# A change to a kernel

A Trainium2 kernel in raw Bass. Each change is traced through the code before it is run; then its result is given, and at the end why.

## The inputs

From the reference program:

~~~python
D_MODEL = 1024
BATCH = 1
SEQ = 256
DEPTH = 2
GRID_W = 64
CTX_LEN = 256
BLOCK = 128
EPS = 1e-6
ROPE_THETA = 10000.0
A_HEADS = 8
A_KV_HEADS = 2
A_HEAD_DIM = 128
A_Q = A_HEADS * A_HEAD_DIM
A_KV = A_KV_HEADS * A_HEAD_DIM
B_WIDTH = 512
B_CONV = 31
EVEN_IN = A_Q + 2 * A_KV + 2 * B_WIDTH
EVEN_OUT = A_Q + B_WIDTH
C_HEADS = 16
C_KV_HEADS = 2
C_HEAD_DIM = 64
C_WINDOW = 128
C_Q = C_HEADS * C_HEAD_DIM
C_KV = C_KV_HEADS * C_HEAD_DIM
D_INNER = 1024
D_HEAD_DIM = 64
D_HEADS = D_INNER // D_HEAD_DIM
D_STATE = 128
D_GROUPS = 2
D_CONV = 5
D_CHUNK = 128
D_XBC = D_INNER + 2 * D_GROUPS * D_STATE
ODD_CTX_LO = C_Q
ODD_CTX_HI = C_Q + 2 * C_KV + D_XBC + 2 * D_HEADS
ODD_IN = ODD_CTX_HI + D_INNER
ODD_OUT = C_Q + D_INNER
FFN_HIDDEN = -(-8 * D_MODEL // (3 * 256)) * 256
kernel_name = 'hybrid_prefix_diffusion_trunk'
~~~

The reference program's inputs, by name, type and shape:

~~~text
x: float32 [1, 256, 1024]
c: float32 [1, 1024]
ctx: float32 [1, 256, 1024]
c_ctx: float32 [1024]
mod_w: float32 [2, 1024, 6144]
mod_b: float32 [2, 6144]
norm1_g: float32 [2, 1024]
norm2_g: float32 [2, 1024]
ffn_w_in: float32 [2, 1024, 5632]
ffn_w_out: float32 [2, 2816, 1024]
ev_w_in: float32 [1, 1024, 2560]
ev_w_out: float32 [1, 1536, 1024]
ev_q_g: float32 [1, 128]
ev_k_g: float32 [1, 128]
ev_dw_w: float32 [1, 31, 512]
ev_dw_b: float32 [1, 512]
ev_cn_g: float32 [1, 512]
ev_cn_b: float32 [1, 512]
od_w_in: float32 [1, 1024, 3872]
od_w_out: float32 [1, 2048, 1024]
od_q_g: float32 [1, 64]
od_k_g: float32 [1, 64]
od_sink: float32 [1, 16]
od_conv_w: float32 [1, 5, 1536]
od_conv_b: float32 [1, 1536]
od_dt_bias: float32 [1, 2, 16]
od_A_log: float32 [1, 2, 16]
od_D: float32 [1, 16]
od_gnorm_g: float32 [1, 1024]
~~~

## The kernel

This version passes the check below. Parts that the changes do not touch are left out, as marked.

~~~python
import math
from contextlib import ExitStack
import numpy as np
import concourse.bass as bass
from concourse import mybir
F32 = mybir.dt.float32
F32R = mybir.dt.float32r
BF16 = mybir.dt.bfloat16
ALU = mybir.AluOpType
ACT = mybir.ActivationFunctionType
AX = mybir.AxisListType
P = 128
D = 1024
KD = D // P
LAT = 256
CTX = 256
T = LAT + CTX
TT = T // P
LT = LAT // P
DEPTH = 2
# ... lines 21 to 32 left out
BC = 256
RAW_SLOTS = 4
# ... lines 35 to 92 left out
DWB, CNG, CNB, CVB, GNG, CVEC, AQG, AKG, CQG, CKG, CVW = 128, 132, 136, 140, 152, 160, 176, 177, 178, 179, 180
DWW = 240
VEC_N = 364
SH1, SC1, G1, SH2, SC2, G2 = 0, 8, 16, 24, 32, 40
class Chain:
    def __init__(self, eng, sem):
        self.eng, self.sem, self.n = eng, sem, 0
    def mark(self, ins):
        ins.then_inc(self.sem, 1)
        self.n += 1
        return self.n
    def need(self, count):
        self.eng.wait_ge(self.sem, count)
# ... lines 106 to 109 left out
def build_trunk(nc, a, out):
    with ExitStack() as ctx:
# ... lines 112 to 130 left out
        Hhi = view("Hhi", [KD, T], r_h, F32R)
        Hlo = view("Hlo", [KD, T], r_h + KD * T * 4, F32R)
# ... lines 133 to 136 left out
        raw = view("raw", [RAW_SLOTS, 2048], r_raw)
        w_hi = view("w_hi", [2, 2048], r_split, F32R)
        w_lo = view("w_lo", [2, 2048], r_split + 16384, F32R)
        const = view("const", [CONST_N], r_const)
        modc = view("modc", [512], region(2048))
        vec = view("vec", [VEC_N], region(VEC_N * 4))
        cvec = view("cvec", [KD, 32], region(1024))
        mod = view("mod", [DEPTH, 48, 2], region(768))
        gain = view("gain", [4, KD, 2], region(256))
# ... lines 146 to 148 left out
        sm, smC = view("sm", [3, 8], r_sm), view("smC", [3, 8, 2], r_sm)
# ... lines 150 to 152 left out
        epsc = view("epsc", [1], region(32))
# ... lines 154 to 156 left out
        vrow = view("vrow", [3, P], r_big)
        x_rms = view("x_rms", [KD, T], r_h + KD * T * 4)
        n_h = view("n_h", [4, T], r_misc)
# ... lines 160 to 167 left out
        ptap = view("ptap", [T], r_big + 20480)
# ... lines 169 to 218 left out
        def cst(name, lo=0, hi=None, p0=0, p1=P):
            s, n = CONST_COLS[name]
            return const[p0:p1, s + lo:s + (n if hi is None else hi)]
        acc = psum("acc", [P, 4, 512])
        pmod = psum("pmod", [P, 512])
        p5 = psum("p5", [P, 512])
        p67 = psum("p67", [P, 2, 512])
        p6, p7 = p67[:, 0, :], p67[:, 1, :]
# ... lines 227 to 229 left out
        S = {}
        def s(name):
            if name not in S:
                S[name] = sem(name)
            return S[name]
        raw_loaded = [s(f"raw_loaded{i}") for i in range(RAW_SLOTS)]
        hi_split, lo_split, block_done = s("hi_split"), s("lo_split"), s("block_done")
# ... lines 237 to 255 left out
        for n, (_, src, col) in enumerate(blocksA):
# ... lines 257 to 284 left out
        for n, (kind, src, col) in enumerate(blocksC):
# ... lines 286 to 299 left out
        w_raw = [r for r, i in enumerate(stream) if i[0] == "w"]
# ... lines 301 to 303 left out
        def raw_block(r, kt, cols=BC):
            return raw[:, r % RAW_SLOTS, 0:kt * cols].rearrange("p (k n) -> p k n", k=kt)
        def split_block(w, kt, cols=BC):
            return [x[:, w % 2, 0:kt * cols].rearrange("p (k n) -> p k n", k=kt) for x in (w_hi, w_lo)]
        block = ctx.enter_context(nc.Block())
        fold = lambda x: x.rearrange("l (f p) -> (l f) p", p=P)
        VECTORS = [
            (1, CVEC - 128, 8, fold(a["c"])), (1, CVEC - 120, 8, a["c_ctx"].rearrange("(f p) -> f p", p=P)),
# ... lines 312 to 318 left out
        def small_rows(eng, part):
            for slot, r0, n, src in VECTORS[part::2]:
                eng.dma_start(vrow[r0:r0 + n, slot, :], src).then_inc(s("small_loaded"), 16)
            r0, name = ((CQG, "od_q_g"), (CKG, "od_k_g"))[part]
            for half in range(2):
                eng.dma_start(vrow[r0 - 128:r0 - 127, 1, half * C_HD:(half + 1) * C_HD], a[name])\
# ... lines 325 to 334 stand in the diff
                last = r - RAW_SLOTS
                if last in m_index:
                    sp.wait_ge(mod_used, m_index[last] + 1)
                else:
                    sp.wait_ge(lo_split, w_index[last] + 1)
            def load(r):
                item = stream[r]
                free(r)
                if item[0] == "mod":
                    _, l, j, k = item
                    sp.dma_start(raw[:, r % RAW_SLOTS, :],
                                 a["mod_w"][l, k * P:(k + 1) * P, j * MOD_COLS:(j + 1) * MOD_COLS])\
                        .then_inc(raw_loaded[r % RAW_SLOTS], 16)
                else:
                    _, src, k0, kt, col, cols = item
                    sp.dma_start(raw_block(r, kt, cols), src[:, k0:k0 + kt, col:col + cols])\
                        .then_inc(raw_loaded[r % RAW_SLOTS], 16)
            def load_loop(r, w, times, where):
                with sp.Fori(0, times) as it:
                    for q in range(4):
                        sp.wait_ge(lo_split, at(w + q - RAW_SLOTS + 1, it, 4))
                        src, kt = where(q, it)
                        sp.dma_start(raw_block(r + q, kt), src).then_inc(raw_loaded[(r + q) % RAW_SLOTS], 16)
            def load_ffn(l):
                r, w = FF[l]
                for half, nt in enumerate(HALF):
                    t0 = sum(HALF[:half])
                    alone = 1 - half
                    if alone:
# ... lines 364 to 369 left out
                        if l == 0:
                            sp.wait_ge(mod_used, 4 * KD)
                            sp.wait_ge(lo_split, w)
# ... lines 373 to 389 left out
            for r in range(FF[0][0]):
                if r == KD + 2:
                    first = sum(CONST_COLS["spread"])
                    sp.dma_start(const[:, first:], a["const"][:, first:]).then_inc(s("tables_loaded"), 16)
# ... lines 394 to 405 left out
            for half in range(2):
                for c in range(LT):
                    sp.wait_ge(*((s("out_first"), c + 1) if half == 0 else (s(f"out_ready{c}"), 1)))
                    cols = slice(512 * half, 512 * half + 512)
                    sp.dma_start(out[0, c * P:(c + 1) * P, cols], otile[:, c, cols]).then_inc(s("out_stored"), 16)
            sp.wait_ge(s("out_stored"), 16 * 2 * LT)
        def splitters(eng, kind):
            def split(w, it=None):
                r = w_raw[w]
                kt, cols = (8, BC) if it is not None else (stream[r][3], stream[r][5])
                n = kt * cols
                if kind == "hi":
                    eng.wait_ge(raw_loaded[r % RAW_SLOTS], at(16 * (r // RAW_SLOTS + 1), it, 16))
                    if w >= 2:
                        eng.wait_ge(block_done, at(w - 1, it, 4))
                    nc.scalar.activation(w_hi[:, w % 2, 0:n], raw[:, r % RAW_SLOTS, 0:n], ACT.Copy).then_inc(hi_split, 1)
                else:
                    eng.wait_ge(hi_split, at(w + 1, it, 4))
                    nc.vector.tensor_tensor(w_lo[:, w % 2, 0:n], raw[:, r % RAW_SLOTS, 0:n],
                                            w_hi[:, w % 2, 0:n].bitcast(F32), ALU.subtract).then_inc(lo_split, 1)
# ... lines 426 to 446 left out
        for kind, _, _ in blocksA:
# ... lines 448 to 463 left out
        for kind, _, _ in blocksC:
            who = {"x": "act", "dt": "act", "kv": "act", "q": "act", "z": "act"}[kind]
            reads[who] += 1
            C_READS.append((who, reads[who]))
        after_C_in = dict(reads)
        reads["dve"] += 4
        ffn_reads()
        @block.gpsimd
# ... lines 472 to 485 stand in the diff
            pool.wait_ge(s("pads_C"), 2)
            for i in range(8, XBC_T):
                pool.wait_ge(read_act, C_READS[x_block(i // 2)][1])
                o, src = conv_C(i)
                z = ptapC[:, 0:2, :] if i < 10 else ptapC[:, 0, :]
                step(nc.gpsimd.tensor_scalar(o, src(0), cvw(0, i), vec[:, CVB + i:CVB + i + 1], ALU.mult, ALU.add))
                for tap in range(1, S_CONV):
                    step(nc.gpsimd.tensor_scalar(z, src(tap), cvw(tap, i), 0.0, ALU.mult, ALU.add))
                    ins = nc.gpsimd.tensor_tensor(o, o, z, ALU.add)
# ... lines 495 to 498 left out
            pool.wait_ge(block_done, C_OUT)
            pool.wait_ge(s("da_ready"), 1)
            for k, (b, c, d) in enumerate(SEG):
# ... lines 502 to 513 left out
        @block.scalar
        def _(act):
            step = Chain(act, s("act_step"))
            split = splitters(act, "hi")
            A = nc.scalar.activation
# ... lines 519 to 528 stand in the diff
                elif n:
                    act.wait_ge(read_dve, updates + f // 2 + 1)
                if f >= 2:
                    act.wait_ge(s("ss_mm"), KD * n + f - 1)
                A(n_sq[:, f % 2, 0:t], X[:, f, 0:t], ACT.Square).then_inc(s("sq_ready"), 1)
            for f in range(1, KD, 2):
                act.wait_ge(s("xT_done"), f + 1)
                A(X[:, f, :], acc[:, f % 4, :], ACT.Copy).then_inc(s("xT_act"), 1)
                act.wait_ge(s("xT_dve"), f // 2 + 1)
# ... lines 538 to 543 stand in the diff
                A(n_rt[0:used, :], p5[0:used, 0:P], ACT.Sqrt, scale=1.0 / D, bias=epsc[0:used, 0:1])\
                    .then_inc(s("rt_ready"), 1)
            def norm(n, t, block):
                root(n, t)
                split(block)
                l, sh = n // 2, (SH1, SH2)[n % 2]
                for f in range(KD):
                    act.wait_ge(s("h_ready"), KD * n + f + 1)
                    for v in range(t // LAT):
                        cols = slice(v * LAT, (v + 1) * LAT)
# ... lines 554 to 566 stand in the diff
                if kind == "g":
                    A(sgate[:, n:n + 2, :], acc[:, lo:lo + 2, :], ACT.Sigmoid).then_inc(read_act, 1)
                if kind in ("k", "q"):
                    if nk >= 2:
                        act.wait_ge(s("aux_done"), nk - 1)
                    if nk == 0:
                        act.wait_ge(s("h_lo"), KD)
                    step(A(sqA[:, nk % 2, :, :], acc[:, lo:lo + 2, :], ACT.Square))
                    g0 = AKG if kind == "k" else AQG
                    A(QK[:, 2 * nk:2 * nk + 2, :], acc[:, lo:lo + 2, :], ACT.Copy,
                      scale=vec[:, g0:g0 + 1]).then_inc(read_act, 1)
                    nk += 1
                if nk == 2 and kind == "q":
                    act.wait_ge(s("aux_done"), 1)
                    for h in range(A_KV):
                        A(krt[:, h, :], (p5, p7)[h][:, :], ACT.Sqrt, scale=1.0 / A_HD, bias=epsc[:, 0:1])\
                            .then_inc(s("krt_ready"), 1)
            act.wait_ge(s("qrow_T"), 1)
            A(qsc[:, :, :], p5[:, 0:64].rearrange("p (t h) -> p t h", t=TT), ACT.Sqrt, scale=1.0 / A_HD,
              bias=epsc[:, 0:1]).then_inc(s("qsc_root"), 1)
            def attention(layer, units, O_hi, tile_units, pr, prT, nk_of, qcol, at_end, sink=None, between=None):
                n0 = layer * 32
                def out_hi(tile):
                    act.wait_ge(s("pv_done"), n0 + tile_units * (tile + 1))
                    w = tile_units * P if layer == 0 else LAT
                    A(O_hi[:, tile, 0:w], po[tile % 2][:, 0:w], ACT.Copy).then_inc(s("o_hi"), 1)
                def exp(u):
# ... lines 594 to 598 left out
                    A(pr[:, u % 3, c0 * P:T], sbank[u % 3][:, c0 * P:T], ACT.Exp, scale=qcol(u),
                      bias=sm[:, u % 3, 1:2], accum_out=sm[:, u % 3, 2:3]).then_inc(s("exp_done"), 1)
                    if sink is not None:
                        A(sm[:, u % 3, 3:4], sink(u), ACT.Exp, bias=sm[:, u % 3, 1:2]).then_inc(s("sink_done"), 1)
# ... lines 603 to 613 left out
            def copy_T(u, n, nk_of, prT):
# ... lines 615 to 618 left out
                A(prT[:, u % 2, 0:w], acc[:, 2 + u % 2, 0:w], ACT.Copy).then_inc(s("pT_copied"), 1)
# ... lines 620 to 625 left out
            def conv_activation():
                split(A_OUT + 1)
                act.wait_ge(s("var_mm"), BT)
                A(l_rt[:, :], pmod[:, :], ACT.Sqrt, scale=1.0 / B_WIDTH, bias=epsc[:, 0:1]).then_inc(s("lrt_ready"), 1)
                for n, i in enumerate(CONV_ORDER):
# ... lines 631 to 634 left out
                    step(A(yz[:, i % 2, :], yc[:, i, :], ACT.Silu, scale=vec[:, CNG + i:CNG + i + 1],
                           bias=vec[:, CNB + i:CNB + i + 1]))
                    A(hid_hi[:, 8 + i, :], yz[:, i % 2, :], ACT.Copy).then_inc(s("mixA_hi"), 1)
# ... lines 638 to 651 left out
            def ffn(l, t):
                w = FF[l][1]
                for half, nt in enumerate(HALF):
                    def gate(w, q, it, pair, per):
                        split(w + q + 2, it)
                        act.wait_ge(block_done, at(w + q + 1, it, 4))
                        act.wait_ge(read_dve, at(FFN_READS[l][2 * half]["dve"] + pair, it, per))
                        A(f_gate[:, :, 0:t], acc[:, 0:2, 0:t], ACT.Silu).then_inc(read_act, 1)
                    def up(w, q, it, pair, per, hcol):
                        split(w + q + 2, it)
                        act.wait_ge(read_dve, at(FFN_READS[l][2 * half]["dve"] + pair + 1, it, per))
                        A(hcol, f_h[:, :, 0:t], ACT.Copy).then_inc(s("hid_hi_done"), 1)
# ... lines 664 to 688 left out
            def silu_xc(tiles_):
                for i in tiles_:
                    act.wait_ge(s("conv_C_dve") if i < 8 else s("conv_C_pool"), i + 1 if i < 8 else i - 7)
                    o = XC[:, i, :] if i < 10 else Cc[:, i - 10, :]
                    A(o, o, ACT.Silu).then_inc(s("xc_ready"), 1)
            def xs_copy(k):
                act.wait_ge(s("xsT_done"), k + 1)
                A(xs_half(k), XS_BANK[k][:, :].rearrange("p (b n) -> p b n", b=2), ACT.Copy).then_inc(s("xs_act"), 1)
            for n, (kind, _, _) in enumerate(blocksC):
                if n:
                    split(w + n + 1)
                lo = 2 * (n % 2)
# ... lines 701 to 717 left out
                act.wait_ge(block_done, w + n + 1)
                if kind == "x":
# ... lines 720 to 730 left out
                    else:
                        A(XB[:, 10:12, 0, 2:2 + LAT], acc[:, lo:lo + 2, 0:LAT], ACT.Copy).then_inc(read_act, 1)
                elif kind == "dt":
                    A(dtT[0:32, :], acc[0:32, lo, :], ACT.Copy).then_inc(read_act, 1)
                elif kind == "kv":
                    step(A(sqK, acc[:, lo, :].rearrange("p (s t) -> p s t", s=2), ACT.Square))
                    step(A(Kc[:, :], acc[:, lo, :], ACT.Copy, scale=vec[:, CKG:CKG + 1]))
                    A(vT[:, :], acc[:, lo + 1, :], ACT.Copy).then_inc(read_act, 1)
                elif kind == "q":
# ... lines 740 to 744 left out
                    if nq == 0:
# ... lines 746 to 749 left out
                        A(Vc[:, :, :], pmod[:, :].rearrange("p (t n) -> p t n", t=TT), ACT.Copy).then_inc(s("v_ready"), 1)
# ... lines 751 to 756 left out
                elif kind == "z":
                    f = 2 * (n - 12)
                    A(Z[:, f:f + 2, :], acc[:, lo:lo + 2, 0:LAT], ACT.Silu).then_inc(read_act, 1)
            for k in range(4):
                act.wait_ge(s("xw_used"), (2, 2, 5, 5)[k])
                A(state[:, k // 2 * 2, k % 2, :], stbank[k // 2 * 4 + k % 2], ACT.Copy).then_inc(s("state_act"), 1)
# ... lines 763 to 779 left out
            A(qsc[:, 0:LT, :], qsc[:, 0:LT, :], ACT.Sqrt, scale=1.0 / C_HD, bias=epsc[:, 0:1]).then_inc(s("qsc_root"), 1)
            act.wait_ge(s("ssy_mm"), KD)
            A(yrs[:, :], pmod[:, 0:LAT], ACT.Sqrt, scale=1.0 / S_INNER, bias=epsc[:, 0:1]).then_inc(s("yrt_ready"), 1)
            def gated_hi(p):
                if 1 <= p <= 4:
                    for f in (2 * p - 2, 2 * p - 1):
                        act.wait_ge(s("yn_C"), f + 1)
                        A(mixC_hi[:, 8 + f, :], yN[:, f, :], ACT.Copy).then_inc(s("mixC_hi_done"), 1)
            def exp_pair(p):
# ... lines 789 to 792 left out
                for e in range(2):
                    h = 2 * tile + e
                    A(probC[:, p % 3, e, :], acc[:, 2 * (p % 2) + e, :], ACT.Exp, scale=qsc[:, t, h:h + 1],
                      bias=smC[:, p % 3, 1, e:e + 1], accum_out=smC[:, p % 3, 2, e:e + 1]).then_inc(s("expC_done"), 1)
                act.wait_ge(s("skC_ready"), p + 1)
                A(smC[:, p % 3, 3, :], smC[:, p % 3, 7, :], ACT.Exp).then_inc(s("sinkC_done"), 1)
            def out_hi_C(tile):
                act.wait_ge(s("pvC_done"), 2 * tile + 2)
                A(mixC_hi[:, tile, :], p5[:, 0:LAT], ACT.Copy).then_inc(s("o_hi"), 1)
            exp_pair(0)
            for p in range(PAIRS):
# ... lines 804 to 808 left out
                A(probTC[:, p % 2, :, :], p67[:, :, :], ACT.Copy).then_inc(s("pTC_copied"), 1)
# ... lines 810 to 812 left out
            split(C_OUT + 1)
# ... lines 814 to 818 left out
            A(otile[:, 1, 512:1024], OUT_BANK[1][1][:, :], ACT.Copy).then_inc(s("out_ready1"), 1)
        @block.vector
        def _(dve):
            step = Chain(dve, s("dve_step"))
            split = splitters(dve, "lo")
# ... lines 824 to 838 stand in the diff
                for v in range(2):
                    src = pmod[:, :].rearrange("p (b g c) -> p g b c", b=4, g=4)[:, :, :, v]
                    b0 = MODB + 48 * l + 16 * j
                    step(V_.tensor_tensor(mod[:, l, 16 * j:16 * j + 16, v].rearrange("p (g b) -> p g b", g=4), src,
                                          vec[:, b0:b0 + 16].rearrange("p (g b) -> p g b", g=4), ALU.add))
                norm_of = {0: (2 * l, SC1, N1G), 2: (2 * l + 1, SC2, N2G)}.get(j)
                if norm_of:
                    k, sc, g0 = norm_of
                    for v in range(2):
                        step(V_.scalar_tensor_tensor(out=gain[:, k, :, v], in0=mod[:, l, sc:sc + KD, v], scalar=1.0,
                                                     in1=vec[:, g0 + KD * l:g0 + KD * (l + 1)], op0=ALU.add,
                                                     op1=ALU.mult))
                V_.memset(ysum[:, 0:1], 0.0).then_inc(s("mod_ready"), 1)
            def scaled(f, t, o):
                return V_.tensor_tensor(o, X[:, f, 0:t], p6[:, 0:t], ALU.mult)
            def inverse_root(n, t):
                used = 32 * (t // P)
# ... lines 856 to 869 stand in the diff
                def gained(f):
                    for v, cols in halves:
                        ins = V_.scalar_tensor_tensor(out=n_h[:, f % 4, cols], in0=X[:, f, cols],
                                                      scalar=gain[:, n, f, v:v + 1], in1=p6[:, cols], op0=ALU.mult,
                                                      op1=ALU.mult)
                    ins.then_inc(s("h_ready"), 1)
                def low(f):
                    dve.wait_ge(s("h_hi"), KD * n + f + 1)
                    for v, cols in halves:
                        ins = V_.scalar_tensor_tensor(out=Hlo[:, f, cols], in0=n_h[:, f % 4, cols],
                                                      scalar=mod[:, l, sh + f, v:v + 1], in1=Hhi[:, f, cols].bitcast(F32),
                                                      op0=ALU.add, op1=ALU.subtract)
                    ins.then_inc(s("h_lo"), 1)
                inverse_root(n, t)
                gained(0)
                for f in range(KD):
                    if f + 1 < KD:
                        gained(f + 1)
                    low(f)
                    if f == 3:
# ... lines 890 to 910 stand in the diff
                V_.tensor_tensor(out2, out2, tmp, ALU.add).then_inc(s("rope_done"), 1)
            def both(x):
                return x.unsqueeze(1).to_broadcast([P, 2, LAT])
            taps = [(tap, 2 * half + i) for half in range(BT // 2) for tap in range(B_CONV) for i in range(2)]
            tile_count, count = {}, [0]
            def conv_taps(n):
                for _ in range(min(n, len(taps))):
                    tap, i = taps.pop(0)
                    y = Y[:, i, :].rearrange("p (s t) -> p s t", s=2)
                    if tap == 0:
                        ins = V_.tensor_scalar(y, U[:, i, :, 0:LAT], vec[:, DWW + i:DWW + i + 1],
                                               vec[:, DWB + i:DWB + i + 1], ALU.mult, ALU.add)
                    else:
                        dve.wait_ge(s("conv_dve"), tile_count[i])
                        col = vec[:, DWW + tap * BT + i:DWW + tap * BT + i + 1]
                        ins = V_.scalar_tensor_tensor(out=y, in0=U[:, i, :, tap:tap + LAT], scalar=col, in1=y,
                                                      op0=ALU.mult, op1=ALU.add)
# ... lines 928 to 930 left out
            def conv_input(n):
                i0, lo = 2 * (n // 2), 2 * (n % 2)
                dve.wait_ge(block_done, n + 1)
# ... lines 934 to 948 left out
                V_.tensor_tensor(QK[:, h, :], QK[:, h, :], krt[:, h, :], ALU.mult).then_inc(s("k_scaled"), 1)
            dve.wait_ge(s("pads_A"), 1)
            for n in range(len(blocksA)):
                if n and blocksA[n - 1][0] == "a":
                    conv_input(n - 1)
# ... lines 954 to 960 stand in the diff
                    rope_tile(n - 6)
                if n in (7, 8):
                    scale_key(n - 7)
                conv_taps(TAPS[n][1])
            dve.wait_ge(s("aux_done"), 5)
            V_.tensor_copy(qrow[0:16, :], p7[0:16, :]).then_inc(s("qrow_ready"), 1)
            rope_tile(4)
            conv_taps(1)
            dve.wait_ge(block_done, len(blocksA))
# ... lines 970 to 975 left out
            def attention(layer, O_hi, O_lo, pr, nk_of, qcol, at_end, sink=None, between=None):
                n0 = 32 * layer
                def softmax_step(v, u):
# ... lines 979 to 1003 left out
                    if u is not None:
                        step.need(inverse)
                        p_ = pr[:, u % 3, nk_of(u)[0] * P:T]
                        V_.tensor_scalar(p_, p_, sm[:, u % 3, 4:5], None, ALU.mult).then_inc(s("p_norm"), 1)
                def out_lo(tile):
                    dve.wait_ge(s("o_hi"), 8 * layer + tile + 1)
                    w = T if layer == 0 else LAT
                    V_.tensor_tensor(O_lo[:, tile, 0:w], po[tile % 2][:, 0:w], O_hi[:, tile, 0:w].bitcast(F32),
                                     ALU.subtract).then_inc(s("o_lo"), 1)
# ... lines 1013 to 1029 left out
            def conv_centre(u):
                for i in {CONV_STATS + 1: (0, 1), CONV_STATS + 2: (2, 3)}.get(u, ()):
                    dve.wait_ge(s("mu_mm"), 1)
                    V_.scalar_tensor_tensor(out=yc[:, i, :], in0=pmod[:, :], scalar=-1.0 / B_WIDTH, in1=Y[:, i, :],
                                            op0=ALU.mult, op1=ALU.add).then_inc(s("yc_ready"), 1)
            def conv_norm():
# ... lines 1036 to 1040 left out
                for n, i in enumerate(CONV_ORDER):
                    dve.wait_ge(s("mixA_hi"), n + 1)
                    V_.tensor_tensor(hid_lo[:, 8 + i, :], yz[:, i % 2, :], hid_hi[:, 8 + i, :].bitcast(F32),
                                     ALU.subtract).then_inc(s("mixA_lo"), 1)
            attention(0, hid_hi, hid_lo, prob, lambda u: (0, 4) if u % 4 < 2 else (2, 2),
                      lambda u: qsc[:, u % 4, u // 4:u // 4 + 1], conv_norm, between=conv_centre)
            def update(l, g0, pair, m, t, it=None, norm=0):
                for i in range(2):
                    if i and norm:
                        ins.then_inc(s("x_first"), 1)
                        dve.wait_ge(block_done, LAST[norm - 1])
                    for v in range(t // LAT):
                        cols = slice(v * LAT, (v + 1) * LAT)
# ... lines 1054 to 1061 left out
            def out_projection(w, l, t, first=0):
                for n, (pair, _) in enumerate(OUT_ORDER[l]):
                    if n >= first:
                        split(w + n + 1)
                    if n in (2, 3, 5):
                        dve.wait_ge(block_done, w + n + 1)
# ... lines 1068 to 1075 left out
            def ffn(l, t):
                w = FF[l][1]
                hid = sum(HALF) // 2 * l
                for half, nt in enumerate(HALF):
                    R = FFN_READS[l][2 * half]
                    def up(w, q, it, pair, per, hi, lo):
                        split(w + q + 1, it)
                        dve.wait_ge(block_done, at(w + q + 1, it, 4))
# ... lines 1084 to 1088 left out
                        V_.tensor_tensor(lo, f_h[:, :, 0:t], hi.bitcast(F32), ALU.subtract).then_inc(s("hid_lo_done"), 1)
                        dve.wait_ge(s("hid_lo_done"), at(hid + pair + 1, it, per))
                    n_in = nt // 4
                    with dve.Fori(0, n_in) as it:
                        for p_ in range(2):
                            cols = bass.ds(it * 4 + 2 * p_, 2)
# ... lines 1095 to 1101 left out
                    if half == 0:
                        if l == 0:
                            mod_final(3)
                        with dve.Fori(0, 2) as it:
                            for q in range(4):
                                split(w + q + 2, it)
                                if q % 2:
                                    dve.wait_ge(block_done, at(w + q + 1, it, 4))
                                    update(l, G2, q // 2, 2 * (q // 2), t, it)
                    else:
                        for q in range(8):
# ... lines 1113 to 1117 left out
                            elif q % 2:
                                dve.wait_ge(block_done, w + q + 1)
# ... lines 1120 to 1170 left out
            for n, (kind, _, _) in enumerate(blocksC):
# ... lines 1172 to 1217 left out
                if n in (1, 3, 4, 5):
# ... lines 1219 to 1221 left out
                    for tap in range(S_CONV):
                        for i in (2 * j, 2 * j + 1):
                            o, src = conv_C(i)
# ... lines 1225 to 1309 left out
            def gated_norm(p):
# ... lines 1311 to 1318 left out
                if 2 <= p < 6:
                    for f in (2 * p - 4, 2 * p - 3):
                        dve.wait_ge(s("mixC_hi_done"), f + 1)
                        V_.tensor_tensor(mixC_lo[:, 8 + f, :], yN[:, f, :], mixC_hi[:, 8 + f, :].bitcast(F32),
                                         ALU.subtract).then_inc(s("mixC_lo_done"), 1)
            def softmax_pairs(v, u):
# ... lines 1325 to 1340 left out
                if v is not None:
# ... lines 1342 to 1345 left out
                    V_.scalar_tensor_tensor(out=sv[:, 7, :], in0=sv[:, 5, :], scalar=-1.0, in1=SINK[:, heads2],
                                            op0=ALU.mult, op1=ALU.add).then_inc(s("skC_ready"), 1)
# ... lines 1348 to 1367 left out
            split(C_OUT + 1)
# ... lines 1369 to 1373 left out
            V_.tensor_copy(otile[:, 0, 512:1024], OUT_BANK[1][0][:, :]).then_inc(s("out_ready0"), 1)
        @block.tensor
        def _(pe):
            mm = nc.tensor.matmul
            ident = cst("ident")
# ... lines 1379 to 1390 stand in the diff
                    ins = T_(acc[:, f % 4, t * P:(t + 1) * P], xin[:, t, f * P:(f + 1) * P])
                ins.then_inc(s("xT_done"), 1)
            def mod_unit(m):
                n, k = m // KD, m % KD
                r = m_raw[m]
                pe.wait_ge(raw_loaded[r % RAW_SLOTS], 16 * (r // RAW_SLOTS + 1))
                if m == 0:
                    pe.wait_ge(s("cvec_ready"), 1)
                if k == 0 and n:
                    pe.wait_ge(s("mod_ready"), n)
                if k == 0 and n == 3:
                    pe.wait_ge(s("lrt_ready"), 1)
                if k == 0 and n == 5:
                    pe.wait_ge(s("yrt_ready"), 1)
                for g in range(4):
                    ins = mm(pmod[32 * g:32 * g + 32, :], cvec[:, k, :], raw[:, r % RAW_SLOTS, g * 512:(g + 1) * 512],
# ... lines 1407 to 1414 stand in the diff
                pe.wait_ge(s("sq_ready"), KD * n + f + 1)
                for g in range(t // P):
                    ins = mm(p5[32 * g:32 * g + 32, 0:P], cst("ones", 0, 32), n_sq[:, f % 2, g * P:(g + 1) * P],
                             start=(f == 0), stop=(f == KD - 1))
                ins.then_inc(s("ss_mm"), 1)
            def spread_roots(n, t):
# ... lines 1421 to 1434 left out
            def product(outs, hi, lo, rhs, kts, first=True, last=True, ready=None, apart=False):
                order = [(m, j) for m in range(len(outs)) for j in range(kts)]
                if ready is not None:
                    order.sort(key=lambda mj: mj[1])
                for m, j in order:
                    if ready is not None and m == 0:
                        ready(j)
                    cols = slice(m * P, (m + 1) * P)
                    xh, xl = rhs(j)
                    mm(outs[m], hi[:, j, cols], xh, start=(first and j == 0), stop=False)
                    mm(outs[m], hi[:, j, cols], xl, start=False, stop=False)
                    ins = mm(outs[m], lo[:, j, cols], xh, start=False, stop=(last and j == kts - 1))
# ... lines 1447 to 1455 stand in the diff
                            for m, o in enumerate(outs):
                                cols = slice(m * width, (m + 1) * width)
                                mm(o, hi[:, j, cols], xh, start=(j == 0), stop=False)
                                mm(o, hi[:, j, cols], xl, start=False, stop=False)
                                ins = mm(o, lo[:, j, cols], xh, start=False, stop=(j == KD - 1))
                        if j0:
                            ins.then_inc(block_done, 1)
            def token_product(o, hi, lo, tt, cols):
                for j in range(KD):
                    xh, xl = (h[:, j, tt * P:(tt + 1) * P] for h in (Hhi, Hlo))
                    mm(o, xh, hi[:, j, cols], start=(j == 0), stop=False)
                    mm(o, xl, hi[:, j, cols], start=False, stop=False)
                    ins = mm(o, xh, lo[:, j, cols], start=False, stop=(j == KD - 1))
                return ins
            def stream_in(n):
                return lambda j: pe.wait_ge(s("h_lo"), KD * n + j + 1)
            H = lambda t: (lambda j: (Hhi[:, j, 0:t], Hlo[:, j, 0:t]))
            def auxA(m):
                n = 4 + m
                pe.wait_ge(read_act, A_READS[n][1])
                if m == 0:
                    mm(p5[:, :], cst("ones"), sqA[:, 0, 0, :], start=True, stop=True)
                    mm(p7[:, :], cst("ones"), sqA[:, 0, 1, :], start=True, stop=True)
                else:
                    if m == 1:
                        pe.wait_ge(s("krt_ready"), 2)
                    for i in range(2):
                        h = 2 * (m - 1) + i
                        mm(p7[0:16, :], cst("headA", 15 - h, 31 - h), sqA[:, m % 2, i, :], start=(h == 0),
# ... lines 1485 to 1488 left out
                    ins = mm(ROT_BANK[m % 2][:, i * LAT:(i + 1) * LAT], cst("rotA"), QK[:, 2 * m + i, 0:LAT], start=True, stop=True)
                ins.then_inc(s("aux_done"), 1)
            for n, (kind, _, _) in enumerate(blocksA):
                lo = 2 * (n % 2)
# ... lines 1493 to 1511 stand in the diff
                    pe.wait_ge(s("tables_loaded"), 16)
                    auxA(0)
                if 6 <= n <= 8:
                    auxA(n - 5)
            def query_roots():
                pe.wait_ge(s("qrow_ready"), 1)
                pe.wait_ge(s("rope_done"), 4)
                for t in range(TT):
                    ins = T_(p5[:, 16 * t:16 * t + 16], qrow[0:16, t * P:(t + 1) * P], 16)
# ... lines 1521 to 1524 left out
            def conv_sums(u):
                if u == CONV_STATS:
                    pe.wait_ge(s("conv_dve"), BT * B_CONV)
                    pe.wait_ge(s("mod_ready"), 3)
# ... lines 1529 to 1531 left out
                for i in {CONV_STATS + 3: (0, 1), CONV_STATS + 5: (2, 3)}.get(u, ()):
                    pe.wait_ge(s("yc_ready"), BT)
                    pe.wait_ge(s("yq_ready"), i + 1)
                    mm(pmod[:, :], cst("ones"), yq[:, i % 2, :], start=(i == 0), stop=(i == BT - 1)).then_inc(s("var_mm"), 1)
# ... lines 1536 to 1576 left out
            def scoresA(u):
                h, t = u // 4, u % 4
                cols = slice(0, T) if t < LT else slice(LAT, T)
# ... lines 1580 to 1592 left out
            def out_block(l, n):
                w, kt, hi, lo, t, reads0, waits, norm = OUT[l]
# ... lines 1595 to 1599 left out
                pe.wait_ge(lo_split, w + n + 1)
                w_h, w_l = split_block(w + n, kt)
                second = n in (2, 3, 5, 7)
                product([acc[:, 2 * (pair % 2) + m, 0:t] for m in range(2)], w_h, w_l,
                        lambda j: (hi[:, kt * part + j, 0:t], lo[:, kt * part + j, 0:t]), kt,
                        first=not second, last=second, apart=n == 7).then_inc(block_done, 1)
                square_sums(norm, n, t)
            OUT = ((A_OUT, 6, hid_hi, hid_lo, T, after_A_in["dve"],
# ... lines 1608 to 1619 left out
            def out_turn(half):
                for b in range(4):
# ... lines 1622 to 1624 left out
                    for c in range(LT):
                        T_(OUT_BANK[half][c][:, b * P:(b + 1) * P], X[:, f, c * P:(c + 1) * P])\
                            .then_inc(s(f"oT_done{half}"), 1)
            def ffn(l, t):
                w = FF[l][1]
                hid = sum(HALF) // 2 * l
                for half, nt in enumerate(HALF):
# ... lines 1632 to 1634 left out
                    def up_or_gate(w, q, it, pair, per):
                        side = q % 2
                        pe.wait_ge(read_dve if side else read_act, at(R["dve" if side else "act"] + pair, it, per))
                        pe.wait_ge(lo_split, at(w + q + 1, it, 4))
                        w_h, w_l = split_block(w + q, KD)
                        product([acc[:, 2 * side + m, 0:t] for m in range(2)], w_h, w_l, H(t), KD)\
                            .then_inc(block_done, 1)
                    alone = 1 - half
                    if alone:
                        pe.wait_ge(read_dve, R["dve"])
                        pe.wait_ge(lo_split, w + 1)
                        both_ready = stream_in(2 * l + 1)
                        def first_ready(j, w=w):
                            both_ready(j)
                            if j == KD // 2 - 1:
                                pe.wait_ge(lo_split, w + 2)
# ... lines 1651 to 1666 left out
                    def ffn_out(w, q, it, per, pair_use):
# ... lines 1668 to 1674 left out
                        w_h, w_l = split_block(w + q, kt)
# ... lines 1676 to 1724 left out
            for n, (kind, _, _) in enumerate(blocksC):
                lo = 2 * (n % 2)
# ... lines 1727 to 1738 left out
                elif kind == "dt":
                    pe.wait_ge(lo_split, w + n + 1)
                    w_h, w_l = split_block(w + n, KD, 32)
# ... lines 1742 to 1747 left out
                elif n > 1:
                    pe.wait_ge(lo_split, w + n + 1)
                    w_h, w_l = split_block(w + n, KD)
# ... lines 1751 to 1836 left out
            for k in range(16):
# ... lines 1838 to 1841 left out
                outs = [acc[64 * (h % 2):64 * (h % 2) + 64, b, h // 2 * LAT + c * P:h // 2 * LAT + (c + 1) * P]
# ... lines 1843 to 1954 left out
~~~

## The check

Each version is built for the chip and then run in the instruction-level simulator with its race detector on. The run must end, and the outputs must be finite and agree with the reference within bounds. A version can fail by a data race, a semaphore race, a deadlock, NaN or inf, wrong values, a read of memory that it has not written, or a refusal by the build. The simulator fills memory that was never written with NaN and refuses most reads of bytes that still belong to an earlier tile.

## Change 1, to the kernel above

~~~diff
--- before.py
+++ after.py
@@ -325,10 +325,10 @@
                     .then_inc(s("small_loaded"), 16)
         @block.sync
         def _(sp):
+            small_rows(sp, 0)
             for t in range(0, TT, LT):
                 src = (a["x"] if t < LT else a["ctx"])[0]
                 sp.dma_start(xin[:, t:t + LT, :], src.rearrange("(t p) d -> p t d", p=P)).then_inc(s("x_loaded"), 16)
-            small_rows(sp, 0)
             def free(r):
                 if r < RAW_SLOTS:
                     return
@@ -472,14 +472,6 @@
         def _(pool):
             step = Chain(pool, s("pool_step"))
             nc.gpsimd.memset(U[:, :, :, :], 0.0).then_inc(s("pads_A"), 1)
-            for f in range(KD):
-                if f % 2:
-                    pool.wait_ge(s("h_lo_dve"), f // 2 + 1)
-                    nc.gpsimd.memset(ptap[:, f:f + 1], 0.0).then_inc(s("h_lo"), 1)
-                    continue
-                pool.wait_ge(s("h_hi"), f + 1)
-                nc.gpsimd.tensor_tensor(Hlo[:, f, :], n_h[:, f % 4, :], Hhi[:, f, :].bitcast(F32), ALU.subtract)\
-                    .then_inc(s("h_lo"), 1)
             pool.wait_ge(s("h_lo"), 3 * KD)
             nc.gpsimd.memset(XB[:, :, :, 0:2], 0.0).then_inc(s("pads_C"), 1)
             nc.gpsimd.memset(XB[:, :, :, 2 + LAT:4 + LAT], 0.0).then_inc(s("pads_C"), 1)
@@ -519,10 +511,13 @@
             first = sum(CONST_COLS["spread"])
             act.dma_start(const[:, 0:first], a["const"][:, 0:first]).then_inc(s("const_loaded"), 16)
             small_rows(act, 1)
-            act.wait_ge(s("vec_ready"), 1)
             act.wait_ge(s("cvec_zero"), 1)
-            A(cvec[:, :, 0:2], vec[:, CVEC:CVEC + 16].rearrange("p (v k) -> p k v", v=2), ACT.Silu)\
-                .then_inc(s("cvec_ready"), 1)
+            A(sm[:, 0, 7:8], epsc[:, 0:1], ACT.Silu)
+            def condition():
+                act.wait_ge(s("vec_ready"), 1)
+                act.wait_ge(s("cvec_zero"), 2)
+                A(cvec[:, :, 0:2], vec[:, CVEC:CVEC + 16].rearrange("p (v k) -> p k v", v=2), ACT.Silu)\
+                    .then_inc(s("cvec_ready"), 1)
             def square(n, f, t, updates=0):
                 if n and f == KD - 2:
                     act.wait_ge(s("x_first"), n)
@@ -538,6 +533,8 @@
                 square(0, f - 1, T)
                 act.wait_ge(s("xT_act"), f // 2 + 1)
                 square(0, f, T)
+                if f == 3:
+                    condition()
             def root(n, t):
                 act.wait_ge(s("ss_mm"), KD * (n + 1))
                 used = 32 * (t // P)
@@ -554,13 +551,24 @@
                         ins = A(Hhi[:, f, cols], n_h[:, f % 4, cols], ACT.Identity, bias=mod[:, l, sh + f, v:v + 1])
                     ins.then_inc(s("h_hi"), 1)
             root(0, T)
-            split(0)
+            act.wait_ge(raw_loaded[w_raw[0] % RAW_SLOTS], 16 * (w_raw[0] // RAW_SLOTS + 1))
+            for half, done in enumerate((s("first_hi"), hi_split)):
+                cols = slice(1024 * half, 1024 * half + 1024)
+                A(w_hi[:, 0, cols], raw[:, w_raw[0] % RAW_SLOTS, cols], ACT.Copy).then_inc(done, 1)
+            act.wait_ge(s("mod_ready"), 1)
             for f in range(KD):
-                act.wait_ge(s("h_ready"), f + 1)
-                A(Hhi[:, f, :], n_h[:, f % 4, :], ACT.Copy).then_inc(s("h_hi"), 1)
+                act.wait_ge(s("x_rms_ready"), f + 1)
+                for v in range(2):
+                    cols = slice(v * LAT, (v + 1) * LAT)
+                    ins = A(Hhi[:, f, cols], x_rms[:, f, cols], ACT.Identity, scale=gain[:, 0, f, v:v + 1],
+                            bias=mod[:, 0, SH1 + f, v:v + 1])
+                ins.then_inc(s("h_hi"), 1)
+                if f == 3:
+                    split(1)
             nk = 0
             for n, (kind, _, _) in enumerate(blocksA):
-                split(n + 1)
+                if n:
+                    split(n + 1)
                 lo = 2 * (n % 2)
                 if kind in ("g", "k", "q"):
                     act.wait_ge(block_done, n + 1)
@@ -824,15 +832,23 @@
             V_ = nc.vector
             V_.memset(epsc[:, :], EPS).then_inc(s("cvec_zero"), 1)
             V_.memset(cvec[:, :, :], 0.0).then_inc(s("cvec_zero"), 1)
-            dve.wait_ge(s("vec_T"), 1)
-            V_.tensor_copy(vec[:, :], p7[:, 0:VEC_N]).then_inc(s("vec_ready"), 1)
             for f in range(0, KD, 2):
+                if f == 4:
+                    dve.wait_ge(s("vec_T"), 1)
+                    V_.tensor_copy(vec[:, :], p7[:, 0:VEC_N]).then_inc(s("vec_ready"), 1)
                 dve.wait_ge(s("xT_done"), f + 1)
                 V_.tensor_copy(X[:, f, :], acc[:, f % 4, :]).then_inc(s("xT_dve"), 1)
             GROUPS = [(l, j) for l in range(DEPTH) for j in range(3)]
             def mod_copy(n):
                 dve.wait_ge(mod_used, KD * (n + 1))
-                V_.tensor_copy(modc[:, :], pmod[:, :]).then_inc(s("modc_ready"), 1)
+                if n == 0:
+                    for b in range(4):
+                        ins = V_.tensor_copy(modc[:, b * P:(b + 1) * P], pmod[:, b * P:(b + 1) * P])
+                        if b < 3:
+                            ins.then_inc(s("modc_part"), 1)
+                else:
+                    ins = V_.tensor_copy(modc[:, :], pmod[:, :])
+                ins.then_inc(s("modc_ready"), 1)
             def mod_final(n):
                 l, j = GROUPS[n]
                 dve.wait_ge(s("modT_done"), n + 1)
@@ -856,14 +872,6 @@
                 dve.wait_ge(s("rt_ready"), n + 1)
                 V_.reciprocal(n_rs[0:used, :], n_rt[0:used, :]).then_inc(s("rs_ready"), 1)
                 dve.wait_ge(s("rs_spread"), n + 1)
-            def modulated(n, f, t, src):
-                l, sh = n // 2, (SH1, SH2)[n % 2]
-                if f >= 4:
-                    dve.wait_ge(s("h_lo"), KD * n + f - 3)
-                for v in range(t // LAT):
-                    ins = V_.tensor_scalar(n_h[:, f % 4, v * LAT:(v + 1) * LAT], src[:, v * LAT:(v + 1) * LAT],
-                                           gain[:, n, f, v:v + 1], mod[:, l, sh + f, v:v + 1], ALU.mult, ALU.add)
-                ins.then_inc(s("h_ready"), 1)
             def norm(n, t, block):
                 l, sh = n // 2, (SH1, SH2)[n % 2]
                 halves = [(v, slice(v * LAT, (v + 1) * LAT)) for v in range(t // LAT)]
@@ -890,21 +898,38 @@
                         split(block)
             inverse_root(0, T)
             for f in range(KD):
-                ins = scaled(f, T, x_rms[:, f, :])
-            x_scaled = step.mark(ins)
+                scaled(f, T, x_rms[:, f, :]).then_inc(s("x_rms_ready"), 1)
             mod_copy(0)
             mod_final(0)
-            step.need(x_scaled)
-            modulated(0, 0, T, x_rms[:, 0, :])
-            modulated(0, 1, T, x_rms[:, 1, :])
-            split(0)
-            for f in range(2, KD + 2, 2):
-                if f < KD:
-                    modulated(0, f, T, x_rms[:, f, :])
-                    modulated(0, f + 1, T, x_rms[:, f + 1, :])
-                dve.wait_ge(s("h_hi"), f)
-                V_.tensor_tensor(Hlo[:, f - 1, :], n_h[:, (f - 1) % 4, :], Hhi[:, f - 1, :].bitcast(F32),
-                                 ALU.subtract).then_inc(s("h_lo_dve"), 1)
+            dve.wait_ge(s("mod_ready"), 1)
+            def first_modulated(f):
+                dve.wait_ge(s("x_rms_ready"), f + 1)
+                if f >= 4:
+                    dve.wait_ge(s("h_lo"), f - 3)
+                for v in range(2):
+                    cols = slice(v * LAT, (v + 1) * LAT)
+                    ins = V_.tensor_scalar(n_h[:, f % 4, cols], x_rms[:, f, cols], gain[:, 0, f, v:v + 1],
+                                           mod[:, 0, SH1 + f, v:v + 1], ALU.mult, ALU.add)
+                ins.then_inc(s("h_ready"), 1)
+            def first_split(half, ready, done):
+                cols = slice(1024 * half, 1024 * half + 1024)
+                dve.wait_ge(ready, 1)
+                V_.tensor_tensor(w_lo[:, 0, cols], raw[:, w_raw[0] % RAW_SLOTS, cols], w_hi[:, 0, cols].bitcast(F32),
+                                 ALU.subtract).then_inc(done, 1)
+            first_modulated(0)
+            for f in range(KD):
+                if f + 1 < KD:
+                    first_modulated(f + 1)
+                dve.wait_ge(s("h_ready"), f + 1)
+                dve.wait_ge(s("h_hi"), f + 1)
+                V_.tensor_tensor(Hlo[:, f, :], n_h[:, f % 4, :], Hhi[:, f, :].bitcast(F32), ALU.subtract)\
+                    .then_inc(s("h_lo"), 1)
+                if f == 0:
+                    first_split(0, s("first_hi"), s("first_lo"))
+                if f == 1:
+                    first_split(1, hi_split, lo_split)
+                if f == 4:
+                    split(1)
             def rope(out2, rot, tmp, cos, sin):
                 step(V_.tensor_tensor(tmp, rot, sin, ALU.mult))
                 step(V_.tensor_tensor(out2, out2, cos, ALU.mult))
@@ -954,7 +979,8 @@
                 conv_taps(TAPS[n][0])
                 if n == 9:
                     mod_copy(1)
-                split(n + 1)
+                if n:
+                    split(n + 1)
                 if n == 6:
                     dve.wait_ge(s("tables_loaded"), 16)
                 if n >= 6:
@@ -1379,12 +1405,13 @@
             def T_(o, x, n=P):
                 return nc.tensor.transpose(o, x, cst("ident", 0, n, 0, n))
             pe.wait_ge(s("const_loaded"), 16)
-            pe.wait_ge(s("small_loaded"), 16 * (len(VECTORS) + 4))
-            T_(p7[:, 0:128], vrow[:, 0, :])
-            T_(p7[:, 128:240], vrow[0:112, 1, :], 112)
-            T_(p7[:, 240:364], vrow[0:124, 2, :], 124).then_inc(s("vec_T"), 1)
             pe.wait_ge(s("x_loaded"), 32)
             for f in range(KD):
+                if f == 4:
+                    pe.wait_ge(s("small_loaded"), 16 * (len(VECTORS) + 4))
+                    T_(p7[:, 0:128], vrow[:, 0, :])
+                    T_(p7[:, 128:240], vrow[0:112, 1, :], 112)
+                    T_(p7[:, 240:364], vrow[0:124, 2, :], 124).then_inc(s("vec_T"), 1)
                 if f >= 4:
                     pe.wait_ge(s("xT_act") if f % 2 else s("xT_dve"), (f - 4) // 2 + 1)
                 for t in range(TT):
@@ -1407,8 +1434,11 @@
                              start=(k == 0), stop=(k == KD - 1))
                 ins.then_inc(mod_used, 1)
             def mod_T(n):
-                pe.wait_ge(s("modc_ready"), n + 1)
+                if n:
+                    pe.wait_ge(s("modc_ready"), n + 1)
                 for b in range(4):
+                    if n == 0:
+                        pe.wait_ge(*((s("modc_part"), b + 1) if b < 3 else (s("modc_ready"), 1)))
                     ins = T_(pmod[:, b * P:(b + 1) * P], modc[:, b * P:(b + 1) * P])
                 ins.then_inc(s("modT_done"), 1)
             def sum_square(n, f, t):
@@ -1447,9 +1477,11 @@
                     if apart and m == 0 and j == kts - 1:
                         ins.then_inc(s("first_done"), 1)
                 return ins
-            def paired_product(blocks, rhs, ready):
+            def paired_product(blocks, rhs, ready, enter=None):
                 for j0 in (0, KD // 2):
-                    for outs, hi, lo, width in blocks:
+                    for b, (outs, hi, lo, width) in enumerate(blocks):
+                        if enter is not None:
+                            enter(b, j0)
                         for j in range(j0, j0 + KD // 2):
                             ready(j)
                             xh, xl = rhs(j)
@@ -1493,19 +1525,26 @@
                 if n >= 2:
                     who, count = A_READS[n - 2]
                     pe.wait_ge(read_act if who == "act" else read_dve, count)
-                pe.wait_ge(lo_split, n + 1)
+                if n > 1:
+                    pe.wait_ge(lo_split, n + 1)
                 w_h, w_l = split_block(n, KD)
-                if kind == "v":
+                if n == 0:
+                    def first_weights(b, j0):
+                        if j0 == 0:
+                            pe.wait_ge(*((s("first_lo"), 1) if b == 0 else (lo_split, 2)))
+                    paired_product([([acc[:, 2 * b + m, :] for m in range(2)], *split_block(b, KD), P) for b in range(2)],
+                                   H(T), stream_in(0), first_weights)
+                elif kind == "v":
                     for t in range(TT):
                         ins = token_product(acc[:, lo + t // 2, (t % 2) * BC:(t % 2 + 1) * BC], w_h, w_l, t, slice(0, BC))
                         if t == 1:
                             auxA(4)
                         if t == 2:
                             mod_T(1)
-                else:
-                    ins = product([acc[:, lo + m, :] for m in range(2)], w_h, w_l, H(T), KD,
-                                  ready=stream_in(0) if n == 0 else None)
-                ins.then_inc(block_done, 1)
+                elif n > 1:
+                    ins = product([acc[:, lo + m, :] for m in range(2)], w_h, w_l, H(T), KD)
+                if n > 1:
+                    ins.then_inc(block_done, 1)
                 if 1 <= n <= 8:
                     mod_unit(KD + n - 1)
                 if n == 5:
~~~

### Trace

1. Hunks in order:
   - SP: `small_rows(sp, 0)` moves ahead of the two `xin` loads (`vrow`, `small_loaded`).
   - Pool: the `Hlo` loop goes, with its `h_lo_dve`, `h_hi` waits and `ptap` dummies.
   - ACT start: dummy Silu from `epsc` into `sm[:, 0, 7:8]`; the `cvec` Silu becomes `condition()`, called at f == 3.
   - ACT first norm: block 0 split in halves (`first_hi`, `hi_split`); `Hhi` from `x_rms` with `gain` and `mod`; `split(1)` moves to f == 3.
   - DVE start: the `p7` to `vec` copy moves to f == 4.
   - DVE `mod_copy(0)`: four 128-column copies of `pmod` with `modc_part`, last `modc_ready`.
   - DVE: `modulated` removed; `x_rms_ready`, `first_modulated`, `first_split`, all eight `Hlo` writes.
   - PE: `vrow` transposes at f == 4; `mod_T(0)` waits per quarter; blocks 0 and 1 share `paired_product`.

2. Does the move of the vector transposes close a cycle? PE at f=4 waits `small_loaded`, raised only by DMAs issued by SP and ACT without compute waits; the total `len(VECTORS) + 4` is unchanged. DVE does f=0 and 2, then waits `vec_T`, which PE gives after transposes 0 to 3. PE f=4 needs `xT_dve` 1, f=5 `xT_act` 1, f=6 `xT_dve` 2, f=7 `xT_act` 2. ACT at f=3 raises `xT_act` to 2 before `square(0, 2)`, so PE ends its transposes. Squares 2 and 3 need `ss_mm` 1 and 2, and `condition()` comes after them. A PE order with `mod_unit(0)` before `sum_square(0, 1)` would block, since `mod_unit(0)` waits `cvec_ready`. The issuing lines, 1421 to 1434, are left out; nothing printed shows that order.

3. Are the early ACT accesses fed? `act.wait_ge(s("cvec_zero"), 1)` follows the first DVE memset, which writes `epsc`; `condition()` waits 2, covering the `cvec` memset, and `vec_ready` covers `vec`. The dummy lands at float 7 of `r_sm`, also `smC[:, 0, 3, 1]`, written by ACT again much later. Squares 0 and 1 may now precede `vec_T`; `n_sq`'s placement is left out, while `vrow` is at `r_big`. That alias cannot be judged.

4. `x_rms` and `Hlo` are the same bytes at `r_h + KD * T * 4`. Can `Hlo[f]` overwrite an unread `x_rms[f]`? The DVE waits `h_ready` f+1 for its own reader and `h_hi` f+1, raised on ACT's second half. At f=0, 4 and 7 both waits name counts 1, 5 and 8. Distinct f use distinct bytes. ACT reads after `x_rms_ready` f+1 and `mod_ready` 1, the latter raised after the stepped writes of `mod` and `gain`. The alias is safe.

5. `n_h` has four slots. `first_modulated(4)` waits `h_lo` 1, after `Hlo[0]` consumed slot 0; `first_modulated(7)` waits `h_lo` 4. ACT no longer reads `n_h` here. `h_lo` still gains 8, so the pool's `3 * KD` and ACT's `h_lo` KD wait remain reachable, and the removed `h_lo_dve` has no printed user left.

6. Weight halves: columns 0:1024 are k 0 to 3 of `[8, 256]`. ACT raises `first_hi` 1, then `hi_split` 1; `split(1)` makes it 2. DVE at f=0 waits `first_hi`, f=1 `hi_split` 1, and after f=4 `split(1)` waits `hi_split` 2. ACT issues that split after `h_hi` 4, and DVE f=4 needs `h_hi` 5, issued later by ACT with no need of DVE's split. SP's reuse of block 0's raw slot waits `lo_split` 1, raised by DVE's second half. No cycle or early overwrite.

7. Paired product: (b=0, j 0-3) waits `first_lo`; (b=1, j 0-3) waits `lo_split` 2, before (b=0, j 4-7) needs the second half of slot 0. Accumulators are banks 0 to 3, one per output, so starts do not disturb each other. `block_done` becomes 1 and then 2. At n=1 the loop issues no product and no increment, then `mod_unit(8)`. ACT's `split(2)` waits `block_done` 1, so slot 0 is free. Counts agree with later n+1 waits. The old acc readers are ordered through `h_hi` and `h_lo`.

8. Now `mod_copy(0)` against `mod_T(0)`. `pmod` is `[P, 512]` fp32, 2048 bytes, exactly one bank. The DVE reads it in pieces 0:128, 128:256, 256:384, 384:512; pieces 0 to 2 raise `modc_part`. PE's loop begins:
   `pe.wait_ge(*((s("modc_part"), b + 1) if b < 3 else (s("modc_ready"), 1)))`
   At b=0 it needs count 1 and then issues `T_(pmod[:, b * P:(b + 1) * P], ...)`. At that time DVE is free to run its copy b=1, reading `pmod[:, 128:256]`. The bytes differ: 0 to 511 written, 512 to 1023 read.

9. Do disjoint columns suffice? By the Trainium skill's page "PSUM — Partial Sum Buffer", TensorE writing and VectorE reading the same bank and quadrant at once raises `PSUM_COLLISION`, disjoint columns included; ordering must go by bank. Both accesses cover all 128 partitions, hence every quadrant. Does anything else order T_ b=0 with copy b=1? The DVE copies contain no wait between them, and PE's next wait orders only the second transpose. Copy b=1 is issued immediately after b=0 on the DVE queue, so it should run just as `modc_part` reaches PE. The middle trip repeats this: T_ b=1 after part 2 against copy b=2, and T_ b=2 after part 3 against copy b=3. Only T_ b=3 is behind `modc_ready`. The former single `modc_ready` wait covered all four.

10. Could the values themselves still be right? Each quarter is copied before it is overwritten, and the fp32 transposes do not accumulate onto each other, so byte-level data is sound. For n=1 onward, `if n:` keeps the whole wait. Only the bank-level access is unordered.

11. Operand check: ACT Identity takes `[P, 1]` scale and bias from SBUF and writes F32R `Hhi`; DVE `tensor_scalar` takes two fp32 pointer scalars. Both are legal.

12. Ranking: slots, aliases and counts close on printed lines. The unseen PE order of sums and mod units, and `n_sq`'s placement, remain open. The fault met first is the `pmod` bank, written by PE transposes while the DVE still reads later quarters, with nothing ordering the two. The forecast is a PSUM bank conflict reported as a data race.

Verdict before the run: it fails with a data race (chance of passing: 32 in 100).

### Result

The version failed with a data race.

~~~text
PsumBankConflict: PSUM bank conflict (core 0): PE WRITE(pmod) and the earlier DVE READ(pmod) both use PSUM bank 4, partitions 0-31, and nothing orders them: the earlier instruction is DVE instruction #20 and engine PE is only synchronized with DVE instructions through #17.
Prior Instruction I-2213 : DVE TensorCopy out=[dt.float32@modc_60_set+384:[[512, 128], [1, 128]]] in=[dt.float32@pmod_set+384:[[512, 128], [1, 128]]]  update:S[modc_ready]++1
Current Instruction I-4621 :  PE Matmult wait:S[modc_part]>=1 out=[dt.float32@pmod_set:[[512, 128], [1, 128]]] in=[dt.float32@const_59_set:[[3008, 128], [1, 128]], dt.float32@modc_60_set:[[512, 128], [1, 128]]] start_tensor_calc=True stop_tensor_calc=True is_transpose=True tile_size=(128, 128) tile_position=(0, 0) 
~~~

## Trying a fix

Step 9 found this fault. `I-4621` is `T_` b=0, waiting only `modc_part` 1, so PE knows DVE through #17, the copy of quarter 0. `I-2213`, DVE #20, is quarter 3 (`modc` +384), reading `pmod`, bank 4. The message names partitions 0-31.

~~~diff
--- before.py
+++ after.py
@@ -854,5 +854,5 @@
                 dve.wait_ge(s("modT_done"), n + 1)
                 for v in range(2):
-                    src = pmod[:, :].rearrange("p (b g c) -> p g b c", b=4, g=4)[:, :, :, v]
+                    src = (pmod if n else p7)[:, :].rearrange("p (b g c) -> p g b c", b=4, g=4)[:, :, :, v]
                     b0 = MODB + 48 * l + 16 * j
                     step(V_.tensor_tensor(mod[:, l, 16 * j:16 * j + 16, v].rearrange("p (g b) -> p g b", g=4), src,
@@ -1440,5 +1440,5 @@
                     if n == 0:
                         pe.wait_ge(*((s("modc_part"), b + 1) if b < 3 else (s("modc_ready"), 1)))
-                    ins = T_(pmod[:, b * P:(b + 1) * P], modc[:, b * P:(b + 1) * P])
+                    ins = T_((pmod if n else p7)[:, b * P:(b + 1) * P], modc[:, b * P:(b + 1) * P])
                 ins.then_inc(s("modT_done"), 1)
             def sum_square(n, f, t):
~~~

The quarter copies stay, but `mod_T(0)` writes `p7`, a bank the copies never touch. `modc_part` 1 also follows the DVE copy of `p7` into `vec`. `mod_final(0)` reads `p7` after `modT_done`; `mod_unit(KD)` waits `mod_ready` 1 before `auxA(0)` rewrites that bank. No count moves. The remaining risks are a use of `p7` in lines 1421 to 1434, which is unlikely, and a later fault that the stop hid. Passing is likely. Chance of passing: 85 in 100.

The patched version passed the check.

The run confirms that `mod_T(0)` into `p7` no longer meets the quarter copies; it was not run on a chip. The patch cures the fault: quarter copies and per-quarter waits stay, and no wait was added. It gives up only the use of `pmod` for the first transposes, and occupies `p7` until `mod_final(0)` has read it. That lines 1421 to 1434 leave `p7` alone was a guess; the run found no conflict there.

## Why change 1 failed

The rule is the PSUM page's in the Trainium skill: accesses by two engines must be ordered by bank and quadrant, not by address. Before the change one wait on `modc_ready` put every transpose after the whole read of `pmod`.

A chip would be harmed if the accesses overlap: the PSUM page gives `PSUM_COLLISION`, status 1004 and mostly wrong data for the colliding read (not run).

The trace in hindsight. The forecast was right. Step 8 found the pieces and the per-quarter wait, and step 9 applied the bank rule that decides it. Step 9 pairs each transpose only with the next copy; the message names the last copy against T_ b=0, a wider reach of the same gap. Step 2 left the PE order of sums and mod units open (lines 1421 to 1434), and step 3 left the placement of `n_sq` open. The patched version keeps both and passes, so the check finds no fault there. Step 4's order of `mod_ready` after the stepped writes rests on the DVE memset of `ysum` that raises it, issued after those writes.

To carry over. When one wait on a PSUM copy is split into per-slice waits, check whether the other engine writes back into the same bank while later slices are still being read; disjoint columns of one bank and quadrant do not make that safe.
